# A change to a kernel

A Trainium2 kernel in raw Bass. Each change is traced through the code before it is run; then its result is given, and at the end why.

## The inputs

From the reference program:

~~~python
D_MODEL = 1024
BATCH = 1
SEQ = 512
DEPTH = 2
DEC_BATCH = 1
DEC_SEQ = 32
PAST_LEN = 256
CHUNK = 64
Q_BLOCK = 128
HEAD_DIM = 64
N_DIFF_HEADS = D_MODEL // 256
N_SB_HEADS = D_MODEL // 128
N_FOX_HEADS = D_MODEL // HEAD_DIM
DIFF_W = N_DIFF_HEADS * 2 * HEAD_DIM
SB_W = N_SB_HEADS * HEAD_DIM
FOX_W = N_FOX_HEADS * HEAD_DIM
ROPE_DIM = HEAD_DIM // 4
ROPE_THETA = 500000.0
N_EXPERTS = 16
N_GROUPS = 4
EXPERTS_PER_GROUP = N_EXPERTS // N_GROUPS
TOP_K = 2
D_EXPERT = D_MODEL // 2
N_EVEN = (DEPTH + 1) // 2
N_ODD = DEPTH // 2
FORGET_BIAS_INIT = 3.0
EPS = 1e-6
kernel_name = 'hybrid_stream_diff_sb_fox_moe_step'
_drawn_inputs = setup_inputs
def setup_inputs(seed: int = 0) -> dict:
    key = jax.random.key(seed)
    ks = iter(jax.random.split(key, 40))
    def nrm(shape, scale=1.0):
        return jax.random.normal(next(ks), shape, jnp.float32) * scale
    D = D_MODEL
    return {
        'x_prompt': nrm((BATCH, SEQ, D)),
        'x_sample': nrm((DEC_BATCH, DEC_SEQ, D)),
        'c_prompt': nrm((BATCH, D)),
        'c_sample': nrm((DEC_BATCH, D)),
        'cache_diff_k': nrm((N_EVEN, DEC_BATCH, PAST_LEN, N_DIFF_HEADS, 2 * HEAD_DIM)),
        'cache_diff_v': nrm((N_EVEN, DEC_BATCH, PAST_LEN, N_DIFF_HEADS, 2 * HEAD_DIM)),
        'cache_sb_k': nrm((N_EVEN, DEC_BATCH, PAST_LEN, N_SB_HEADS, HEAD_DIM)),
        'cache_sb_v': nrm((N_EVEN, DEC_BATCH, PAST_LEN, N_SB_HEADS, HEAD_DIM)),
        'cache_fox_k': nrm((N_ODD, DEC_BATCH, PAST_LEN, N_FOX_HEADS, HEAD_DIM)),
        'cache_fox_v': nrm((N_ODD, DEC_BATCH, PAST_LEN, N_FOX_HEADS, HEAD_DIM)),
        'cache_fox_logf': jax.nn.log_sigmoid(FORGET_BIAS_INIT + nrm((N_ODD, DEC_BATCH, PAST_LEN, N_FOX_HEADS))),
        'w_ada': nrm((DEPTH, D, 6 * D), 0.5 * D ** -0.5),
        'b_ada': nrm((DEPTH, 6 * D), 0.02),
        'norm_mix': 1.0 + nrm((DEPTH, D), 0.02),
        'norm_ffn': 1.0 + nrm((DEPTH, D), 0.02),
        'w_in_even': nrm((N_EVEN, D, 3 * DIFF_W + 3 * SB_W), D ** -0.5),
        'w_out_even': nrm((N_EVEN, DIFF_W + SB_W, D), (DIFF_W + SB_W) ** -0.5),
        'diff_lq1': nrm((N_EVEN, HEAD_DIM), 0.1),
        'diff_lk1': nrm((N_EVEN, HEAD_DIM), 0.1),
        'diff_lq2': nrm((N_EVEN, HEAD_DIM), 0.1),
        'diff_lk2': nrm((N_EVEN, HEAD_DIM), 0.1),
        'diff_subln': 1.0 + nrm((N_EVEN, 2 * HEAD_DIM), 0.02),
        'w_in_odd': nrm((N_ODD, D, 3 * FOX_W + N_FOX_HEADS), D ** -0.5),
        'b_forget': FORGET_BIAS_INIT + nrm((N_ODD, N_FOX_HEADS), 0.1),
        'w_out_odd': nrm((N_ODD, FOX_W, D), FOX_W ** -0.5),
        'w_router': nrm((D, N_EXPERTS), D ** -0.5),
        'b_router': nrm((N_EXPERTS,), 0.01),
        'w_gate': nrm((DEPTH, N_EXPERTS, D, D_EXPERT), D ** -0.5),
        'w_up': nrm((DEPTH, N_EXPERTS, D, D_EXPERT), D ** -0.5),
        'w_down': nrm((DEPTH, N_EXPERTS, D_EXPERT, D), D_EXPERT ** -0.5),
        'norm_final': 1.0 + nrm((D,), 0.02),
    }
def setup_inputs(seed=0):
    import zlib
    import numpy as np
    out = dict(_drawn_inputs(seed))
    spreads = {}
    factors = {}
    for name, (base, spread) in spreads.items():
        noise = np.random.default_rng([zlib.crc32(name.encode()), seed]).standard_normal(out[name].shape)
        drawn = base * np.exp(spread * noise) if base else spread * noise
        out[name] = __import__('jax').numpy.asarray(drawn.astype(out[name].dtype))
    for name, factor in factors.items():
        out[name] = (out[name] * factor).astype(out[name].dtype)
    return out
~~~

## The kernel

This version passes the check below. Parts that the changes do not touch are left out, as marked.

~~~python
from contextlib import ExitStack
import numpy as np
import concourse.bass as bass
from concourse import mybir
F32 = mybir.dt.float32
F32R = mybir.dt.float32r
BF16 = mybir.dt.bfloat16
I32 = mybir.dt.int32
ALU = mybir.AluOpType
ACT = mybir.ActivationFunctionType
X = mybir.AxisListType.X
P = 128
D = 1024
KD = D // P
SEQ, DEC, PAST = 512, 32, 256
NT = SEQ // P
TILES = NT + 1
TOK = SEQ + DEC
HD = 64
N_DIFF, N_SB, N_FOX = D // 256, D // 128, D // HD
QKV = 3 * D
CB = 512
NE, NG, EPG = 16, 4, 4
DE = D // 2
KE = DE // P
# ... lines 26 to 30 left out
HT_LEN = KD * TOK + P - DEC
def rows(t):
    return P if t < NT else DEC
def group(t):
    return 0 if t < NT else 1
# ... lines 36 to 48 left out
def encoder_step(nc, a, out, rope_dram):
    ctx = ExitStack()
    with ctx:
# ... lines 52 to 61 left out
        def r32(ap):
            return bass.AP(tensor=rounded[ap.tensor.name], offset=ap.offset, ap=ap.ap)
# ... lines 64 to 69 left out
        hT_flat = sb_both("hT", [P, HT_LEN])
        arena = sb_both("arena", [P, TILES * QKV])
        ring = sb_both("ring", [P, 3, KD * CB])
        bc_at = -(-nc.sbuf_base // 32) * 32
        bc = sb("bc", [P, 4, 2, D])
# ... lines 75 to 78 left out
        G1, A2, B2, G2 = range(4)
# ... lines 80 to 117 left out
        bank = [ctx.enter_context(nc.psum_tensor(f"bank{i}", [P, 512], F32)) for i in range(8)]
        hT = hT_flat[:, 0:KD * TOK].rearrange("p (k c) -> p k c", k=KD)
        hT2_flat = work[:, 0:HT_LEN]
# ... lines 121 to 200 left out
        def rest_sync(sp):
# ... lines 202 to 211 left out
            sp.dma_start(rope[0:DEC, NT, :, :].rearrange("p a b -> p (a b)"),
                         rope_dram[SEQ:TOK, :]).then_inc(g["load_rope"], 16)
            sp.dma_start(logf[:, 4:6, :], a["cache_fox_logf"][0, 0].rearrange("(t p) h -> p t h", p=P)).then_inc(g["load_rope"], 16)
        AD = sems("ada", "w0", "w1", "bias", "mv", "row", "spread", "shift", "stored", "mix", "ffn", "out")
# ... lines 216 to 224 left out
        def ada_bias(sp, l, c, b):
            sp.wait_ge(AD["stored"], 16 * c)
            sp.dma_start(ada_row[:, :], a["b_ada"][l, bass.ds(b * CB, CB)].partition_broadcast(2)).then_inc(AD["bias"], 16)
        def ada_store_before(sp, l, c, b):
            sp.wait_ge(AD["row"], c)
            sp.dma_start(mod_rows[l, :, bass.ds((b - 1) * CB, CB)], ada_row[:, :]).then_inc(AD["stored"], 16)
# ... lines 231 to 255 left out
        def ada_sync(sp):
            for c in range(4):
# ... lines 258 to 264 left out
                if c == 2:
                    sp.dma_start(pre_row, a["b_ada"][0, 0:4 * CB].partition_broadcast(2)).then_inc(AD["bias"], 64)
# ... lines 267 to 275 left out
        def norm_load(sp, l):
            sp.dma_start(normg, a["norm_mix"][l, :].partition_broadcast(P)).then_inc(AD["mix"], 16)
# ... lines 278 to 283 left out
        def ada_pe(pe):
            pe.sem_inc(AD["w0"], 48)
            pe.sem_inc(AD["w1"], 48)
# ... lines 287 to 310 left out
        def ada_act(act):
# ... lines 312 to 315 left out
            for c in range(2):
                for grp in range(2):
                    n = (P, DEC)[grp]
                    act.wait_ge(AD["spread"], 2 * c + grp + 1)
                    act.activation(mod1[0:n, 0, grp, CB * c:CB * c + CB], spread_bank(c, grp)[0:n, :], ACT.Copy).then_inc(AD["shift"], 1)
            act.wait_ge(g["load_rest"], 64)
            act.activation(r32(wf[:, 0, :]), wf[:, 1, :], ACT.Copy).then_inc(g["const"], 1)
            phase_end("act", act)
        def ada_dve(dve):
            def gain(c):
                for grp in range(2):
                    n = (P, DEC)[grp]
                    dve.wait_ge(AD["spread"], 2 * c + grp + 1)
                    cc = slice(CB * (c - 2), CB * (c - 1))
# ... lines 330 to 333 left out
            for c in range(4):
                dve.wait_ge(AD["mv"], 2 * c + 2)
                dve.wait_ge(AD["bias"], 64)
                ada_rows(dve, pre_row[:, CB * c:CB * c + CB], bank[c]).then_inc(AD["row"], 1)
            dve.wait_ge(AD["mix"], 16)
# ... lines 339 to 353 left out
        TILE_ORDER = (NT, 0, 1, 2, 3)
# ... lines 355 to 367 left out
        def row_gains(dve, l):
            s, o = NORM, 2 * l
            dve.wait_ge(AD["mix"], 16 + 80 * l)
            for grp in range(2):
                scale = scale_shift(f"norm_mix{l}", NT * grp)[0]
                dve.scalar_tensor_tensor(out=scale, in0=scale, scalar=1.0, in1=normg[0:(P, DEC)[grp], :],
                                         op0=ALU.add, op1=ALU.mult).then_inc(s["gain"], 1)
            dve.wait_ge(s["gain"], 2 * o + 2)
        def row_scale(dve, l, j):
# ... lines 377 to 379 left out
            dve.scalar_tensor_tensor(out=h_rows[0:r, t, :], in0=x[0:r, t, :], scalar=rstd[0:r, t:t + 1],
                                     in1=scale_shift(f"norm_mix{l}", t)[0], op0=ALU.mult, op1=ALU.mult).then_inc(s["scaled"], 1)
# ... lines 382 to 391 left out
        def row_high(act, l, j):
            s, o = NORM, 2 * l
            for half in range(2):
                act.wait_ge(s["tr"], 10 * o + 2 * j + half + 1)
                act.activation(r32(row_part(hT, j, half)), row_turned(j, half), ACT.Copy).then_inc(s["ev_a"], 1)
# ... lines 397 to 458 left out
        def split_product(acc, rows_hi, rows_lo, w_hi, w_lo, first, last):
            nc.tensor.matmul(acc, rows_hi, w_hi, start=first, stop=False)
            nc.tensor.matmul(acc, rows_hi, w_lo, start=False, stop=False)
            return nc.tensor.matmul(acc, rows_lo, w_hi, start=False, stop=last)
        def tile_cols(flat, k, t):
            c = TOK * k + P * t
            return r32(flat[:, c:c + P])
        NB, BW = 8, 3 * P
# ... lines 467 to 469 left out
        FU = sems("fu", "raw0", "raw1", "hi", "lo", "mm", "smp", "ev_a", "ev_v", "ev_s")
# ... lines 471 to 477 left out
        mix_flat = arena[:, 10624:10624 + HT_LEN]
        mixT = mix_flat[:, 0:KD * TOK].rearrange("p (k c) -> p k c", k=KD)
        def fuse_load(sp, l, b):
            g_b = NB * l + b
            if b >= 1:
                sp.wait_ge(FU["lo"], 4 * g_b)
                sp.wait_ge(FU["smp"], g_b)
            if l == 1:
                w = a["w_in_odd"][0][:, 0:QKV].rearrange("(k p) (s c) -> p k s c", p=P, s=3)
                c0 = P * b
            else:
                w = a["w_in_even"][0][:, 3 * CB * (b // N_DIFF):3 * CB * (b // N_DIFF + 1)].rearrange("(k p) (s c) -> p k s c", p=P, s=3)
                c0 = P * (b % N_DIFF)
            for h in range(2):
                dst = fu_raw[:, 4 * BW * h:4 * BW * (h + 1)].rearrange("p (k s c) -> p k s c", k=4, s=3)
                for k in range(4):
                    sp.dma_start(dst[:, k, :, :], w[:, 4 * h + k, :, c0:c0 + P]).then_inc(FU[f"raw{h}"], 16)
        def fuse_high(act, l, b, q):
            g_b = NB * l + b
            act.wait_ge(FU[f"raw{q // 2}"], 64 * g_b + 64)
            if b >= 2:
                act.wait_ge(FU["mm"], NT * (g_b - 1))
            c = slice(2 * BW * q, 2 * BW * (q + 1))
            act.activation(r32(fu_hi[b % 2][:, c]), fu_raw[:, c], ACT.Copy).then_inc(FU["hi"], 1)
        def fuse_low(dve, l, b, q):
            dve.wait_ge(FU["hi"], 4 * (NB * l + b) + q + 1)
            c = slice(2 * BW * q, 2 * BW * (q + 1))
            dve.tensor_tensor(r32(fu_lo[b % 2][:, c]), fu_raw[:, c], f32(fu_hi[b % 2][:, c]), ALU.subtract).then_inc(FU["lo"], 1)
        def fuse_product(pe, l, n, k0, k1):
# ... lines 507 to 514 left out
            hi, lo = r32(by_row(fu_hi[b % 2])), r32(by_row(fu_lo[b % 2]))
            for k in range(k0, k1):
                if t == 0 and k % 2 == 0:
                    pe.wait_ge(FU["lo"], 4 * (NB * l + b) + k // 2 + 1)
                last = split_product(bank[n % 2][:, 0:BW], tile_cols(hT_flat, k, t), tile_cols(hT2_flat, k, t),
                                     hi[:, k, :], lo[:, k, :], k == 0, k == KD - 1)
            if k1 == KD:
                last.then_inc(FU["mm"], 1)
# ... lines 523 to 532 left out
        def fuse_rows_out(eng, l, n):
# ... lines 534 to 536 left out
            elif t % 2 == 0:
# ... lines 538 to 551 left out
        def fuse_rows_free(eng, l, b):
# ... lines 553 to 556 left out
            elif b - 2 < N_DIFF:
# ... lines 558 to 561 left out
        def fuse_rows_act(act, l, n):
            b, t = n // TILES, n % TILES
            if n < NB * TILES and t in (0, 2):
                act.wait_ge(FU["mm"], NT * (NB * l + b) + t + 1)
                fuse_rows_free(act, l, b)
                act.activation(fu_rows[b % 2][:, t, :], bank[n % 2][:, 0:BW], ACT.Copy).then_inc(FU["ev_a"], 1)
        def fuse_rows_dve(dve, l, n):
            b, t = n // TILES, n % TILES
            if n < NB * TILES and t in (1, 3):
                dve.wait_ge(FU["mm"], NT * (NB * l + b) + t + 1)
                fuse_rows_free(dve, l, b)
# ... lines 573 to 578 stand in the diff
            c = 0
            for src, r in tiles:
                last = nc.tensor.transpose(out_bank[0:np_, c:c + r], src, ident[0:r, 0:r])
                c += r
# ... lines 583 to 587 left out
        F0 = sems("f0", "past0", "past1", "lam", "rope_self", "roped", "tr", "tr_ev", "o_ev")
        DF = sems("df", "s", "m", "e", "self_v", "w", "pt", "pt_ev", "pv", "sq", "ss", "self_a", "rs", "normed")
        SB = sems("sb", "z", "self_a", "e", "sp", "r", "tri", "w", "pv")
        f0_qT = arena[:, 3840:3840 + TOK]
# ... lines 592 to 605 left out
        def even_sync(sp):
# ... lines 607 to 611 left out
            def chunk_rest(c):
                if 4 < c <= 12:
                    ada_store_before(sp, 0, c, c)
                elif c > 12:
# ... lines 616 to 618 left out
                elif c < 16:
# ... lines 620 to 635 left out
        def even_pool(pool):
            heads = lambda n: a["cache_" + n][0, 0].rearrange("(t p) h d -> p t (h d)", p=P)
            def past(i):
                n, c0 = ("diff" if i < N_DIFF else "sb"), P * (i % N_DIFF)
                if i >= 2:
                    pool.wait_ge(F0["tr"], 3 * (i - 2) + 3)
# ... lines 642 to 645 left out
                pool.dma_start(f0_pk[i % 2], heads(n + "_k")[:, :, c0:c0 + P]).then_inc(F0[f"past{i % 2}"], 16)
                pool.dma_start(f0_pv[i % 2], heads(n + "_v")[:, :, c0:c0 + P]).then_inc(F0[f"past{i % 2}"], 16)
            def store(b):
                prompt_rows_out(pool, b)
                sample_rows_out(pool, b)
                if b < N_DIFF:
                    pool.wait_ge(F0["roped"], 2 * b + 2)
# ... lines 653 to 655 left out
                for n, c0 in zip(names, (P, 2 * P)):
                    pool.dma_start(out[n + "_p"][0, 0, :, d, :].rearrange("(t p) h d -> p t (h d)", p=P),
                                 fu_rows[b % 2][:, 0:NT, c0:c0 + P]).then_inc(out_sems[f"kv0_{b % 2}"], 16)
                    pool.dma_start(out[n + "_s"][0, 0, :, d, :].rearrange("p h d -> p (h d)"),
                                 fu_rows[b % 2][0:DEC, NT, c0:c0 + P]).then_inc(out_sems[f"kv0_{b % 2}"], 16)
# ... lines 661 to 684 left out
        def even_pe(pe):
# ... lines 686 to 690 left out
            def turn_q_k(i):
                if i >= 1:
                    unit_free(TILES * i - 2)
                if i < N_DIFF:
                    pe.wait_ge(F0["roped"], 2 * i + 1)
                else:
                    prompt_rows_out(pe, i)
                for n in range(2):
                    transpose_to(fx_bank(TILES * i, n), [(fu_rows[i % 2][:, t, P * n:P * n + P], P) for t in range(NT)],
                                 P).then_inc(F0["tr"], 1)
            def turn_rest(i):
                if i < N_DIFF:
                    pe.wait_ge(F0["roped"], 2 * i + 2)
                else:
                    sample_rows_out(pe, i)
                pe.wait_ge(F0[f"past{i % 2}"], 32 * (i // 2) + 32)
# ... lines 707 to 709 left out
                transpose_to(bank[7], [(f0_pk[i % 2][:, 0, :], P), (f0_pk[i % 2][:, 1, :], P), (new[0:DEC, NT, P:2 * P], DEC),
                                       (new[0:DEC, NT, 0:P], DEC)], P).then_inc(F0["tr"], 1)
            def first(u):
                i, t = u // TILES, u % TILES
                if t == 0:
                    pe.wait_ge(F0["tr_ev"], 3 * i + 3)
# ... lines 716 to 744 left out
            def out_free(u):
                i, t = u // TILES, u % TILES
                if t == 0 and i >= 1:
                    pe.wait_ge(F0["o_ev"], 2 * i)
                elif t == NT:
                    pe.wait_ge(F0["o_ev"], 2 * i + 1)
            def diff_values(u):
                i, t = u // TILES, u % TILES
                r, c0 = rows(t), P * (t % NT)
# ... lines 754 to 806 left out
            def sb_values(u):
# ... lines 808 to 812 left out
                if t < NT:
                    for h in range(2):
                        half, v0 = slice(HD * h, HD * h + HD), 2 * P + HD * h
                        last = nc.tensor.matmul(bank[6][half, P * j:SEQ], new[:, j, v0:v0 + HD], f0_pt[h][:, 0:SEQ - P * j],
                                                start=t == 0, stop=t == NT - 1, skip_group_check=True)
                else:
                    for n in range(3):
                        for h in range(2):
                            half, v0 = slice(HD * h, HD * h + HD), HD * h
# ... lines 822 to 835 left out
            def norm_sum(m):
                pe.wait_ge(DF["sq"], m + 1)
                if m < N_DIFF:
                    pe.wait_ge(F0["tr_ev"], 3 * (m + N_DIFF) + 3)
# ... lines 840 to 849 left out
            for u in range(UNITS):
                i, t = u // TILES, u % TILES
                n = u + TILES + 1
                if t == NT:
                    if i + 1 < NB:
                        turn_q_k(i + 1)
                    second(u)
# ... lines 857 to 864 stand in the diff
                else:
                    first(u + 1)
                    k = 4 if t == 0 else 2
# ... lines 868 to 870 left out
                        fuse_product(pe, 0, n, 0, k)
                    second(u)
                    if t == NT - 1:
# ... lines 874 to 879 stand in the diff
                    elif t == 0:
                        norm_sum(i - N_DIFF)
                    elif t == 1 and i == NB - 1:
                        norm_sum(N_DIFF)
                    elif t == 2:
# ... lines 885 to 892 left out
        def even_act(act):
# ... lines 894 to 958 left out
            def q_out(i):
                act.wait_ge(F0["tr"], 3 * i + 1)
                if i >= 1:
                    scores_done(i)
                act.activation(f0_qT[:, 0:SEQ], fx_bank(TILES * i, 0)[:, :], ACT.Copy, scale=HD ** -0.5).then_inc(F0["tr_ev"], 1)
            def late_out(i):
                act.wait_ge(F0["tr"], 3 * i + 3)
                act.activation(f0_kT[:, SEQ:SEQ + PAST + DEC], bank[7][:, 0:PAST + DEC], ACT.Copy)
                act.activation(f0_qT[:, SEQ:TOK], bank[7][:, PAST + DEC:PAST + 2 * DEC], ACT.Copy,
                               scale=HD ** -0.5).then_inc(F0["tr_ev"], 1)
            def norm_square(m):
                if m < N_DIFF:
                    act.wait_ge(F0["o_ev"], 2 * m + 1)
                    if m >= 1:
                        act.wait_ge(DF["normed"], m)
                    act.activation(df_sq, mixT[:, m, 0:SEQ], ACT.Square).then_inc(DF["sq"], 1)
                else:
                    act.wait_ge(F0["o_ev"], 2 * N_DIFF)
                    act.activation(df_sq_s.rearrange("p (h c) -> p h c", c=DEC), mixT[:, 0:N_DIFF, SEQ:TOK], ACT.Square).then_inc(DF["sq"], 1)
# ... lines 978 to 983 left out
            act.activation(lam[:, 0:2], lam[:, 0:2], ACT.Exp).then_inc(F0["lam"], 1)
# ... lines 985 to 1000 left out
            for u in range(UNITS):
# ... lines 1002 to 1007 left out
                if t < NT:
# ... lines 1009 to 1014 left out
                    elif t == 0 and i == NB - 1:
                        norm_square(N_DIFF)
                    elif t == 1:
# ... lines 1018 to 1026 stand in the diff
                    second(u)
                    if i + 1 < NB:
                        late_out(i + 1)
                    if N_DIFF - 1 <= i < NB - 1:
                        norm_square(i + 1 - N_DIFF)
            phase_end("act", act)
        def even_dve(dve):
# ... lines 1034 to 1040 left out
            def diff_weights(u):
# ... lines 1042 to 1046 left out
                dve.tensor_scalar(small[0:r, o + 5:o + 6], small[0:r, o + 5:o + 6], lam[0:r, 2:3], None, ALU.mult)
                lk.do(dve.tensor_scalar(p[0:r, 0, 0:n], p[0:r, 0, 0:n], small[0:r, o + 4:o + 5], None, ALU.mult))
                dve.scalar_tensor_tensor(out=p[0:r, 0, 0:n], in0=p[0:r, 1, 0:n], scalar=small[0:r, o + 5:o + 6],
                                         in1=p[0:r, 0, 0:n], op0=ALU.mult, op1=ALU.add).then_inc(DF["w"], 1)
# ... lines 1051 to 1063 left out
            def rope_rows(b, t0, nt, r):
# ... lines 1065 to 1070 left out
                rl.step(dve.tensor_tensor(t1, x1, cos, ALU.mult))
                rl.step(dve.tensor_tensor(t2, x2, sin, ALU.mult))
                rl.step(dve.tensor_tensor(t3, x2, cos, ALU.mult))
                rl.do(dve.tensor_tensor(t4, x1, sin, ALU.mult))
                dve.tensor_tensor(x1, t1, t2, ALU.subtract)
                dve.tensor_tensor(x2, t3, t4, ALU.add).then_inc(F0["roped"], 1)
                dve.wait_ge(F0["roped"], 2 * b + 1 + (t0 == NT))
# ... lines 1078 to 1083 left out
            def k_out(i):
                dve.wait_ge(F0["tr"], 3 * i + 2)
# ... lines 1086 to 1090 left out
                dve.tensor_copy(f0_kT[:, 0:SEQ], fx_bank(TILES * i, 1)[:, :]).then_inc(F0["tr_ev"], 1)
            def mixed(i, late):
# ... lines 1093 to 1097 left out
                if late:
                    dve.tensor_copy(mixT[:, i, SEQ:TOK], bank[6][:, 0:DEC]).then_inc(F0["o_ev"], 1)
                else:
                    dve.tensor_copy(mixT[:, i, 0:SEQ], bank[6][:, :]).then_inc(F0["o_ev"], 1)
            def norm_apply(m):
# ... lines 1103 to 1105 left out
                else:
                    o, z = mixT[:, 0:N_DIFF, SEQ:TOK], df_sq_s.rearrange("p (h c) -> p h c", c=DEC)
                dve.scalar_tensor_tensor(out=o, in0=o, scalar=subg[:, :], in1=z, op0=ALU.mult, op1=ALU.mult).then_inc(DF["normed"], 1)
            lk = Link(dve, DF["self_v"])
            rl = Link(dve, F0["rope_self"])
# ... lines 1111 to 1115 left out
            dve.wait_ge(F0["lam"], 1)
# ... lines 1117 to 1136 left out
            for u in range(UNITS):
# ... lines 1138 to 1143 left out
                if t < NT:
# ... lines 1145 to 1151 left out
                        ada_add(dve, ada_chunk(i, 0), bank[7])
                    second(u + 1)
                    if t == 2 and i >= N_DIFF:
# ... lines 1155 to 1163 stand in the diff
                    ada_add(dve, ada_chunk(i, 1), bank[7])
                    mixed(i, False)
                    if i + 1 < NB:
# ... lines 1167 to 1175 left out
        FX = sems("fx", "past0", "past1", "tr", "tr_ev", "s", "m", "e", "p", "pt", "pt_ev", "pv", "o_ev", "self_v")
        fx_qT = [arena[:, 3840 + 1344 * i:3840 + 1344 * i + TOK] for i in range(2)]
        fx_kT = [arena[:, 3840 + 1344 * i + TOK:3840 + 1344 * (i + 1)] for i in range(2)]
# ... lines 1179 to 1182 left out
        fg_y = arena[0:N_FOX, 7552:7552 + TOK]
        fg_e = arena[0:N_FOX, 8096:8096 + TOK]
        fg_logf = arena[0:N_FOX, 8640:8640 + TOK]
# ... lines 1186 to 1188 left out
        def fox_sync(sp):
# ... lines 1190 to 1197 left out
            def store(b):
                prompt_rows_out(sp, NB + b)
                sample_rows_out(sp, NB + b)
                for n, c0 in (("fox_k", P), ("fox_v", 2 * P)):
                    d = slice(2 * b, 2 * b + 2)
                    sp.dma_start(out[n + "_p"][0, 0, :, d, :].rearrange("(t p) h d -> p t (h d)", p=P),
                                 fu_rows[b % 2][:, 0:NT, c0:c0 + P]).then_inc(out_sems[f"kv1_{b % 2}"], 16)
                    sp.dma_start(out[n + "_s"][0, 0, :, d, :].rearrange("p h d -> p (h d)"),
                                 fu_rows[b % 2][0:DEC, NT, c0:c0 + P]).then_inc(out_sems[f"kv1_{b % 2}"], 16)
# ... lines 1207 to 1234 left out
        def fox_pe(pe):
# ... lines 1236 to 1293 left out
            def values(u):
# ... lines 1295 to 1297 left out
                if t == 0 and i >= 1:
                    pe.wait_ge(FX["o_ev"], 2 * i)
                elif t == NT:
                    pe.wait_ge(FX["o_ev"], 2 * i + 1)
                c0 = P * (t % NT)
                tiles = key_tiles(t)
                for n, (j, kr, c) in enumerate(tiles):
                    for h in range(2):
                        half, v0 = slice(HD * h, HD * h + HD), HD * h
                        if j < NT:
                            v = fu_rows[i % 2][:, j, 2 * P + v0:2 * P + v0 + HD]
                        elif j < 6:
# ... lines 1310 to 1312 left out
                        last = nc.tensor.matmul(bank[6][half, c0:c0 + r], v, fx_pt[h][0:kr, r * n:r * n + r],
# ... lines 1314 to 1326 left out
            for u in range(UNITS):
                i, t = u // TILES, u % TILES
                n = u + TILES + 1
                if t == NT:
                    if i + 1 < NB:
                        turn_q_k(i + 1)
                    turn(u)
# ... lines 1334 to 1341 stand in the diff
                else:
                    scores(u + 1)
                    k = 4 if t == 0 else 2
# ... lines 1345 to 1347 left out
                        fuse_product(pe, 1, n, 0, k)
                    turn(u)
                    if t == NT - 1:
# ... lines 1351 to 1356 stand in the diff
                    if t < NT - 1:
                        fuse_product(pe, 1, n, 6, KD)
            phase_end("pe", pe)
        def fox_act(act):
# ... lines 1361 to 1388 left out
            def late_out(i):
                act.wait_ge(FX["tr"], 3 * i + 3)
                act.activation(fx_kT[i % 2][:, SEQ:SEQ + PAST + DEC], bank[7][:, 0:PAST + DEC], ACT.Copy)
                act.activation(fx_qT[i % 2][:, SEQ:TOK], bank[7][:, PAST + DEC:PAST + 2 * DEC], ACT.Copy,
# ... lines 1393 to 1426 left out
            for u in range(UNITS):
# ... lines 1428 to 1432 left out
                    probs(u)
                if t < NT:
                    if i + 2 < NB:
# ... lines 1436 to 1444 stand in the diff
                    turned(u)
                    if i + 1 < NB:
                        late_out(i + 1)
            phase_end("act", act)
        def fox_dve(dve):
# ... lines 1450 to 1456 left out
            def normed(u):
# ... lines 1458 to 1463 left out
                for h in range(2):
                    dve.tensor_scalar(fx_p[u % 2][h][0:r, 0:n], fx_p[u % 2][h][0:r, 0:n], small[0:r, c + h:c + h + 1], None,
                                      ALU.mult).then_inc(FX["p"], 1)
# ... lines 1467 to 1471 left out
            def mixed(i, late):
                dve.wait_ge(FX["pv"], TILES * i + (TILES if late else NT))
                if late:
                    dve.tensor_copy(mixT[:, i, SEQ:TOK], bank[6][:, 0:DEC]).then_inc(FX["o_ev"], 1)
                else:
                    dve.tensor_copy(mixT[:, i, 0:SEQ], bank[6][:, :]).then_inc(FX["o_ev"], 1)
# ... lines 1478 to 1505 left out
            lk.do(dve.tensor_scalar(fg_y[:, SEQ:TOK], bank[6][0:N_FOX, 0:DEC], bf_t[:, :], None, ALU.add))
# ... lines 1507 to 1514 left out
            lk.do(dve.tensor_copy(fg_late[:, PAST:PAST + DEC], fg_logf[:, SEQ:TOK]))
            dve.tensor_tensor_scan(fg_cum[:, 0:SEQ], ones[0:N_FOX, 0:1].to_broadcast([N_FOX, SEQ]), fg_logf[:, 0:SEQ], 0.0,
                                   ALU.mult, ALU.subtract)
            lk.do(dve.tensor_tensor_scan(fg_cum[:, SEQ:SEQ + PAST + DEC], ones[0:N_FOX, 0:1].to_broadcast([N_FOX, PAST + DEC]),
                                         fg_late, 0.0, ALU.mult, ALU.subtract))
# ... lines 1520 to 1528 left out
            for u in range(UNITS):
                i, t = u // TILES, u % TILES
                fuse_rows_dve(dve, 1, u + TILES)
                if t == 0:
                    if i >= 1:
                        mixed(i - 1, True)
                    normed(u)
                if t < NT:
                    maxima(u + 1)
                    if i + 2 < NB:
                        fuse_low(dve, 1, i + 2, t)
# ... lines 1540 to 1548 stand in the diff
                        k_out(i + 1)
                        maxima(u + 1)
            mixed(NB - 1, True)
            phase_end("dve", dve)
# ... lines 1553 to 1598 stand in the diff
                if j in OUT_POOL:
                    pe.wait_ge(s["shifted"], 3 * o + j + 1)
                else:
                    pe.wait_ge(s["shift_v"], 2 * o + j - 2)
                if j >= 1:
                    pe.wait_ge(s["ev_a"], EV_A[o] + j)
                    pe.wait_ge(s["ev_v"], EV_V[o] + j)
                for half in range(2):
                    for k in range(4):
# ... lines 1608 to 1620 stand in the diff
            router_logits(pe, name, TILES - 1).then_inc(RT["logits"], 1)
            phase_end("pe", pe)
        def out_act(act, l):
# ... lines 1624 to 1632 stand in the diff
                act.activation(hT[:, 0:4, cols(OUT_TILES[j])], turned(j, 0), ACT.Copy).then_inc(s["ev_a"], 1)
            for j, t in enumerate(OUT_TILES):
                r = rows(t)
                z = rstd[0:r, t:t + 1]
                act.wait_ge(OUT["add"], 5 * l + j + 1)
# ... lines 1638 to 1645 left out
            phase_end("act", act)
        def turned(j, half):
            return bank[4 + half][:, :].rearrange("p (k c) -> p k c", k=4)[:, :, 0:rows(OUT_TILES[j])]
# ... lines 1649 to 1655 stand in the diff
            for grp in range(2):
                scale = scale_shift(name, NT * grp)[0]
                dve.scalar_tensor_tensor(out=scale, in0=scale, scalar=1.0, in1=normg[0:(P, DEC)[grp], :],
                                         op0=ALU.add, op1=ALU.mult).then_inc(s["gain"], 1)
            dve.wait_ge(AD["out"], 32 * (l + 1))
            dve.wait_ge(s["gain"], 2 * o + 2)
            def evacuate(j):
                dve.wait_ge(s["tr"], 10 * o + 2 * j + 2)
                dve.tensor_copy(hT[:, 4:8, cols(OUT_TILES[j])], turned(j, 1)).then_inc(s["ev_v"], 1)
            for j, t in enumerate(OUT_TILES):
                r, tmp = rows(t), o_tmp[j % 2]
# ... lines 1667 to 1673 stand in the diff
                    evacuate(j - 1)
                dve.wait_ge(s["rstd"], TILES * o + j + 1)
                dve.scalar_tensor_tensor(out=h_rows[0:r, t, :], in0=x[0:r, t, :], scalar=rstd[0:r, t:t + 1],
                                         in1=scale_shift(name, t)[0], op0=ALU.mult, op1=ALU.mult).then_inc(s["scaled"], 1)
# ... lines 1678 to 1682 left out
        def out_pool(pool, l):
            s, o = NORM, 2 * l + 1
            for j in OUT_POOL:
                t = OUT_TILES[j]
# ... lines 1687 to 1690 left out
        MO = sems("mo", "wg0", "wg1", "wu0", "wu1", "wd0", "wd1", "wl0", "wl1", "hi_g", "hi_u", "hi_d", "lo_g", "lo_u", "lo_d",
                  "lop_g", "lop_u", "lop_d", "x", "tx", "xh", "xl", "g", "sg", "u", "a", "at", "ah", "al", "d", "ev", "y", "now_tok", "now_out")
# ... lines 1693 to 1700 left out
        SLAB = KD * CB
        m_low = {"g": ring[:, 0, :], "u": ring[:, 1, :], "d": ring[:, 2, :]}
        m_high = {"g": hT_flat[:, 0:SLAB], "u": work[:, 0:SLAB], "d": arena[:, 10240:10240 + SLAB]}
        def slab_of(c, last_down):
            return "g" if last_down else c
        def piece(v, q):
# ... lines 1707 to 1714 left out
        def split_high(act, c, n, *pieces, last_down=None):
            v = slab_of(c, last_down is not None)
            for q in pieces:
# ... lines 1718 to 1722 left out
                act.activation(r32(piece(m_high[v], q)), piece(m_low[v], q), ACT.Copy).then_inc(MO[f"hi_{c}"], 1)
        def split_low(dve, c, n, *pieces, last_down=False):
# ... lines 1725 to 1764 left out
        def route_act(act, l):
# ... lines 1766 to 1769 left out
            act.activation(e_rows[:, SEQ:TOK], bank[7][0:NE, 0:DEC], ACT.Exp, scale=-1.0).then_inc(s["e"], 1)
# ... lines 1771 to 1794 left out
        def item_rows_in(pool, n, i):
# ... lines 1796 to 1798 left out
            pool.indirect_dma_start(m_x, None, moe_in, bass.IndirectOffsetOnAxis(now_tok[:, :], 0),
                                    bounds_check=TOK - 1, oob_is_err=False).then_inc(MO["x"], 16)
        def item_rows_out(pool, n, i):
# ... lines 1802 to 1804 left out
            pool.indirect_dma_start(moe_out, bass.IndirectOffsetOnAxis(now_out[:, :], 0), m_y, None,
                                    bounds_check=2 * TOK - 1, oob_is_err=False).then_inc(MO["y"], 16)
        def route_dve(dve, l):
# ... lines 1808 to 1810 left out
            sig, sel, pair, selm, tmp, oh1, oh2, dst = rv(1), rv(2), rv(3, 120), rv(5), rv(6), rv(7), rv(8), rv(13)
# ... lines 1812 to 1911 left out
        def moe_sync(sp, l):
# ... lines 1913 to 1920 left out
            sp.wait_ge(OUT["mm"], 10 * (l + 1))
# ... lines 1922 to 1927 left out
            sp.dma_start(moe_in[SEQ:TOK, :], h_rows[0:DEC, NT, :]).then_inc(RT["h"], 16)
# ... lines 1929 to 1954 left out
            else:
                sp.dma_start(nf, a["norm_final"].partition_broadcast(P)).then_inc(AD["mix"], 16)
# ... lines 1957 to 1959 left out
            for c in range(2):
                sp.dma_start(c_y[NT][c][0:DEC, :], moe_out[TOK * c + SEQ:TOK * (c + 1), :]).then_inc(CO[f"y{NT}"], 16)
# ... lines 1962 to 1964 left out
        def moe_pe(pe, l):
# ... lines 1966 to 1980 left out
            def gate_or_up(c, n):
# ... lines 1982 to 1988 left out
                hi, lo = (r32(v[c].rearrange("p (k c) -> p k c", k=KD)) for v in (m_high, m_low))
# ... lines 1990 to 2002 left out
            def down_before(n, last_down=False):
                pe.wait_ge(s["al"], n)
                hi, lo = (r32(v[slab_of("d", last_down)].rearrange("p (k c) -> p k c", k=KE)) for v in (m_high, m_low))
# ... lines 2006 to 2029 left out
        def moe_act(act, l):
# ... lines 2031 to 2046 left out
            def act_high_before(n):
                act.wait_ge(s["at"], n)
                act.activation(r32(m_ah), bank[6][:, :].rearrange("p (k c) -> p k c", k=KE), ACT.Copy).then_inc(s["ah"], 1)
            def results_before(n, stored):
# ... lines 2051 to 2054 left out
                for h in range(2):
                    act.activation(m_y[:, CB * h:CB * h + CB], bank[4 + h][:, :], ACT.Copy,
                                   scale=slot_gate[:, bass.ds(i, 1)]).then_inc(s["ev"], 1)
# ... lines 2058 to 2086 left out
        def moe_dve(dve, l):
# ... lines 2088 to 2099 left out
            def product(n):
                dve.wait_ge(s["u"], n + 1)
                dve.wait_ge(s["sg"], n + 1)
                dve.wait_ge(s["at"], n)
                dve.tensor_tensor(m_a, bank[3][:, :], m_sg, ALU.mult).then_inc(s["a"], 1)
# ... lines 2105 to 2130 left out
        def moe_pool(pool, l):
# ... lines 2132 to 2143 left out
            def rows_out_before(n):
                pool.wait_ge(MO["ev"], 2 * n)
# ... lines 2146 to 2187 left out
        def final_dve(dve):
            dve.wait_ge(AD["mix"], 96 + 16)
            combine(dve, 1, 0)
            for j, t in enumerate(TILE_ORDER):
# ... lines 2192 to 2195 left out
                dve.scalar_tensor_tensor(out=h_rows[0:r, t, :], in0=x[0:r, t, :], scalar=rstd[0:r, t:t + 1],
                                         in1=nf[0:r, :], op0=ALU.mult, op1=ALU.mult).then_inc(NORM["scaled"], 1)
# ... lines 2198 to 2308 left out
~~~

## The check

Each version is built for the chip and then run in the instruction-level simulator with its race detector on. The run must end, and the outputs must be finite and agree with the reference within bounds. A version can fail by a data race, a semaphore race, a deadlock, NaN or inf, wrong values, a read of memory that it has not written, or a refusal by the build. The simulator fills memory that was never written with NaN and refuses most reads of bytes that still belong to an earlier tile.

## Change 1, to the kernel above

~~~diff
--- before.py
+++ after.py
@@ -573,6 +573,7 @@
                 dve.tensor_copy(fu_rows[b % 2][:, t, :], bank[n % 2][:, 0:BW]).then_inc(FU["ev_v"], 1)
         def sample_bank(b):
             return bank[6] if b == 0 else bank[(TILES * b - 1) % 2]
+        OUT_STEP = (((), (0, 1), (2, 3, 4), (5, 6)), ((), (0, 1), (2, 3, 4), (5, 6)))
         def fx_bank(u, h):
             return bank[2 + 2 * (u % 2) + h]
         def transpose_to(out_bank, tiles, np_):
@@ -857,8 +858,12 @@
                     fuse_product(pe, 0, n, 4, 5)
                     if i + 1 < NB:
                         turn_rest(i + 1)
+                    else:
+                        out_product(pe, 0, 0, 0, OUT_KS[0][2:6])
                     fuse_product(pe, 0, n, 5, 7)
                     values(u)
+                    if i == NB - 1:
+                        out_product(pe, 0, 1, 0, OUT_KS[0][2:6])
                     if i + 1 < NB:
                         first(u + 1)
                     fuse_product(pe, 0, n, 7, KD)
@@ -874,6 +879,9 @@
                         fuse_product(pe, 0, n + 1, 0, 4)
                     else:
                         fuse_product(pe, 0, n, k, 6)
+                    if i == NB - 1 and t == NT - 1:
+                        out_product(pe, 0, 0, 0, OUT_KS[0][0:2])
+                        out_product(pe, 0, 1, 0, OUT_KS[0][0:2])
                     values(u)
                     if t == 0 and i < N_DIFF:
                         ada_matvec(pe, ada_chunk(i, 0), bank[7])
@@ -1018,9 +1026,9 @@
                         norm_scale(i - N_DIFF)
                     elif t == 2 and i == NB - 1:
                         norm_scale(N_DIFF)
-                    if i == NB - 1 and t >= 2:
-                        out_high(act, 0, 2 * t - 4)
-                        out_high(act, 0, 2 * t - 3)
+                    if i == NB - 1:
+                        for n in OUT_STEP[0][t]:
+                            out_high(act, 0, n)
                 else:
                     if i + 1 < NB:
                         q_out(i + 1)
@@ -1155,9 +1163,9 @@
                         norm_apply(i - N_DIFF)
                     elif t == 3 and i == NB - 1:
                         norm_apply(N_DIFF)
-                    if i == NB - 1 and t >= 2:
-                        out_low(dve, 0, 2 * t - 4)
-                        out_low(dve, 0, 2 * t - 3)
+                    if i == NB - 1:
+                        for n in OUT_STEP[0][t]:
+                            out_low(dve, 0, n)
                 else:
                     if i + 1 < N_DIFF:
                         rope_sample(i + 1)
@@ -1334,8 +1342,12 @@
                     fuse_product(pe, 1, n, 4, 5)
                     if i + 1 < NB:
                         turn_rest(i + 1)
+                    else:
+                        out_product(pe, 1, 0, 0, OUT_KS[1][4:6])
                     fuse_product(pe, 1, n, 5, 7)
                     values(u)
+                    if i == NB - 1:
+                        out_product(pe, 1, 1, 0, OUT_KS[1][2:6])
                     if i + 1 < NB:
                         scores(u + 1)
                     fuse_product(pe, 1, n, 7, KD)
@@ -1351,6 +1363,9 @@
                         fuse_product(pe, 1, n + 1, 0, 4)
                     else:
                         fuse_product(pe, 1, n, k, 6)
+                    if i == NB - 1 and t == NT - 1:
+                        out_product(pe, 1, 0, 0, OUT_KS[1][0:4])
+                        out_product(pe, 1, 1, 0, OUT_KS[1][0:2])
                     values(u)
                     if t == 1:
                         ada_matvec(pe, i + 16, bank[7])
@@ -1436,9 +1451,9 @@
                         fuse_high(act, 1, i + 2, t)
                     probs(u + 1)
                     turned(u)
-                    if i == NB - 1 and t >= 2:
-                        out_high(act, 1, 2 * t - 4)
-                        out_high(act, 1, 2 * t - 3)
+                    if i == NB - 1:
+                        for n in OUT_STEP[1][t]:
+                            out_high(act, 1, n)
                 else:
                     if i + 1 < NB:
                         q_out(i + 1)
@@ -1540,9 +1555,9 @@
                     if t == 3:
                         ada_add(dve, i + 16, bank[7])
                     normed(u + 1)
-                    if i == NB - 1 and t >= 2:
-                        out_low(dve, 1, 2 * t - 4)
-                        out_low(dve, 1, 2 * t - 3)
+                    if i == NB - 1:
+                        for n in OUT_STEP[1][t]:
+                            out_low(dve, 1, n)
                 else:
                     mixed(i, False)
                     if i + 1 < NB:
@@ -1553,46 +1568,59 @@
         OUT = sems("outp", "w0", "w1", "hi", "lo", "mm", "ev", "add")
         out_hi = [ring[:, 2, :], arena[:, 5120:5120 + KD * CB]]
         o_tmp = [arena[:, 10240 + D * i:10240 + D * (i + 1)] for i in range(2)]
-        OUT_TILES = TILE_ORDER
+        OUT_TILES = (0, 1, NT, 2, 3)
         OUT_POOL = (0, 1, 2)
-        def out_quarter(i):
-            q = i % 4
-            if 4 <= i < 8:
-                c0, c1 = 2 * TOK * q + (P - DEC if q else 0), min(2 * TOK * (q + 1) + P - DEC, KD * TOK)
-                return hT2_flat[:, c0:c1], hT_flat[:, c0:c1], mix_flat[:, c0:c1]
-            n, c = (0 if i < 4 else 1), slice(2 * CB * q, 2 * CB * (q + 1))
-            return out_hi[n][:, c], ring[:, 1 - n, c], ring[:, 1 - n, c]
+        W0, MIX, W1 = ([(c, q) for q in range(4)] for c in ("w0", "mix", "w1"))
+        OUT_PIECES = (W0 + [MIX[2], MIX[0], MIX[1], MIX[3]] + W1, W0 + MIX + W1)
+        def out_piece(piece):
+            c, q = piece
+            if c == "mix":
+                cc = slice(2 * TOK * q, 2 * TOK * (q + 1))
+                return hT2_flat[:, cc], hT_flat[:, cc], mix_flat[:, cc]
+            n, cc = (0 if c == "w0" else 1), slice(2 * CB * q, 2 * CB * (q + 1))
+            return out_hi[n][:, cc], ring[:, 1 - n, cc], ring[:, 1 - n, cc]
+        def out_split(l, *pieces):
+            return 12 * l + max(OUT_PIECES[l].index(v) for v in pieces) + 1
         def out_load_block(sp, l, n):
             sp.wait_ge(FU["mm"], NT * NB * (l + 1))
             sp.dma_start(ring[:, 1 - n, :].rearrange("p (k c) -> p k c", k=KD),
                          a["w_out_even" if l == 0 else "w_out_odd"][0][:, CB * n:CB * n + CB].rearrange("(k p) c -> p k c", p=P)
                          ).then_inc(OUT[f"w{n}"], 16)
         def out_high(act, l, i):
-            hi, low, whole = out_quarter(i)
-            if not 4 <= i < 8:
-                act.wait_ge(OUT[f"w{i // 8}"], 16 * l + 16)
+            c, q = OUT_PIECES[l][i]
+            hi, low, whole = out_piece((c, q))
+            if c != "mix":
+                act.wait_ge(OUT[c], 16 * l + 16)
+            elif q < 3:
+                act.wait_ge((F0, FX)[l]["o_ev"], 2 * (NB - 2))
+                if l == 0 and q < 2:
+                    act.wait_ge(DF["normed"], N_DIFF + 1)
             act.activation(r32(hi), whole, ACT.Copy).then_inc(OUT["hi"], 1)
         def out_low(dve, l, i):
-            hi, low, whole = out_quarter(i)
+            hi, low, whole = out_piece(OUT_PIECES[l][i])
             dve.wait_ge(OUT["hi"], 12 * l + i + 1)
             dve.tensor_tensor(r32(low), whole, f32(hi), ALU.subtract).then_inc(OUT["lo"], 1)
+        def out_product(pe, l, j, n, ks):
+            t = OUT_TILES[j]
+            hi, lo = (r32(v.rearrange("p (k c) -> p k c", k=KD)) for v in (out_hi[n], ring[:, 1 - n, :]))
+            if j >= 2:
+                pe.wait_ge(OUT["ev"], 10 * l + 2 * (j - 2) + n + 1)
+            for k in ks:
+                if j < 2:
+                    pe.wait_ge(OUT["lo"], out_split(l, (f"w{n}", k // 2), ("mix", k // 2)))
+                elif k == 0 and n == 0:
+                    pe.wait_ge(OUT["lo"], out_split(l, *W0, *MIX))
+                last = split_product(bank[2 * n + j % 2][:, :], tile_cols(hT2_flat, k, t), tile_cols(hT_flat, k, t),
+                                     hi[:, k, :], lo[:, k, :], k == OUT_KS[l][0], k == KD - 1)
+            if ks[-1] == KD - 1:
+                last.then_inc(OUT["mm"], 1)
+        OUT_KS = ((4, 5, 0, 1, 2, 3, 6, 7), (0, 1, 2, 3, 4, 5, 6, 7))
         def kv_stored(eng, l):
             for n in range(2):
                 eng.wait_ge(out_sems[f"kv{l}_{n}"], 16 * 2 * NB)
         def out_pe(pe, l):
             s, o = NORM, 2 * l + 1
             name = f"norm_ffn{l}"
-            def product(j, n):
-                t = OUT_TILES[j]
-                hi, lo = (r32(v.rearrange("p (k c) -> p k c", k=KD)) for v in (out_hi[n], ring[:, 1 - n, :]))
-                if j >= 2:
-                    pe.wait_ge(OUT["ev"], 10 * l + 2 * (j - 2) + n + 1)
-                for k in range(KD):
-                    if j == 0 and k % 2 == 0:
-                        pe.wait_ge(OUT["lo"], 12 * l + (4, 8)[n] + k // 2 + 1)
-                    last = split_product(bank[2 * (j % 2) + n][:, :], tile_cols(hT2_flat, k, t), tile_cols(hT_flat, k, t),
-                                         hi[:, k, :], lo[:, k, :], k == 0, k == KD - 1)
-                last.then_inc(OUT["mm"], 1)
             def turn(j):
                 t = OUT_TILES[j]
                 r = rows(t)
@@ -1608,13 +1636,14 @@
                         d0 = P * (4 * half + k)
                         last = nc.tensor.transpose(bank[4 + half][:, P * k:P * k + r], h_rows[0:r, t, d0:d0 + P], ident[0:r, 0:r])
                     last.then_inc(s["tr"], 1)
-            product(0, 0)
-            product(0, 1)
+            for j in range(2):
+                out_product(pe, l, j, 0, OUT_KS[l][6:])
+            out_product(pe, l, 0, 1, OUT_KS[l])
             for j in range(1, TILES):
-                product(j, 0)
                 if j >= 2:
+                    out_product(pe, l, j, 0, OUT_KS[l])
                     router_logits(pe, name, j - 2)
-                product(j, 1)
+                out_product(pe, l, j, 1, OUT_KS[l])
                 turn(j - 1)
             router_logits(pe, name, TILES - 2)
             turn(TILES - 1)
@@ -1624,9 +1653,7 @@
             s, o = NORM, 2 * l + 1
             act.preload_act_table_set("natural_log_exp_and_others")
             act.activation(r32(hT2_flat[:, KD * TOK:HT_LEN]), ones[:, 0:P - DEC], ACT.Copy)
-            for i in range(4, 8):
-                out_high(act, l, i)
-            for i in range(8, 12):
+            for i in range(7, 12):
                 out_high(act, l, i)
             def evacuate(j):
                 act.wait_ge(s["tr"], 10 * o + 2 * j + 1)
@@ -1649,7 +1676,7 @@
         def out_dve(dve, l):
             s, o = NORM, 2 * l + 1
             name = f"norm_ffn{l}"
-            for i in range(4, 12):
+            for i in range(7, 12):
                 out_low(dve, l, i)
             kv_stored(dve, l)
             dve.wait_ge(AD["ffn"], 112 * (l + 1))
@@ -1667,7 +1694,7 @@
                 for n in range(2):
                     c = slice(CB * n, CB * n + CB)
                     dve.wait_ge(OUT["mm"], 10 * l + 2 * j + n + 1)
-                    dve.tensor_tensor(tmp[0:r, c], bank[2 * (j % 2) + n][0:r, :], bc[0:r, G1, group(t), c], ALU.mult).then_inc(OUT["ev"], 1)
+                    dve.tensor_tensor(tmp[0:r, c], bank[2 * n + j % 2][0:r, :], bc[0:r, G1, group(t), c], ALU.mult).then_inc(OUT["ev"], 1)
                 dve.wait_ge(OUT["ev"], 10 * l + 2 * j + 2)
                 dve.tensor_tensor(x[0:r, t, :], x[0:r, t, :], tmp[0:r, :], ALU.add).then_inc(OUT["add"], 1)
                 if j >= 1:
~~~

### Trace

1. The hunks in order.
- `OUT_STEP`: pieces (), (0,1), (2,3,4), (5,6) for t = 0..3.
- `even_pe`, i = 7, t = NT: `out_product(0,0,0,[0,1,2,3])` before `values`, `out_product(0,1,0,…)` after; banks 0, 1.
- `even_pe`, t = 3: k = 4, 5 for j = 0, 1, before `values`.
- `even_act`, `even_dve`: seven `out_high`/`out_low` in place of four; `OUT["hi"]`, `OUT["lo"]`.
- `fox_pe`: t = 3 issues j0 k0..3 and j1 k0,1; t = 4 issues j0 k4,5 and j1 k2..5.
- `fox_act`, `fox_dve`: as in layer 0.
- `OUT_TILES` becomes (0,1,NT,2,3); `out_piece`, `out_split`, `out_high` with new waits, `out_product` on `bank[2*n + j%2]`, `OUT_KS`.
- `out_pe`, `out_act`, `out_dve`: remaining k, pieces 7..11, the new bank index.

2. Piece order. Layer 0: indices 0-3 w0, 4 = mix2, 5 = mix0, 6 = mix1, 7 = mix3, 8-11 w1. Layer 1: 4..7 = mix0..3. Piece mix q covers columns 1088q..1088(q+1), chunks k = 2q, 2q+1. Twelve increments per layer remain, so the `12*l` bases hold.

3. Is `mixT` complete when a mix piece is split early? `o_ev` rises twice per i; `wait_ge(o_ev, 12)` means chunks 0..5 are fully copied, late part included. That covers q = 0, 1, 2. In layer 0, chunks 0..3 are also rescaled by `norm_apply`: `DF["normed"] >= 5`. `norm_apply(N_DIFF)` stands at t = 3, i = 7 on DVE, before the `out_low` loop of t = 3. ACT's pieces 5, 6 wait for it at t = 3; piece 4 (mix2, t = 2) does not need it. Mix3 stays in the out phase. The data dependence is met.

4. Deadlock at t = 3, layer 0? PE waits `lo >= out_split(("w0",2),("mix",2))` = 5, produced by DVE at t = 2 after ACT's piece 4, which needs only `o_ev >= 12`, reached in i = 6. No dependence on `values(38)`. At t = 4, k = 0,1 need lo 6 and k = 2,3 need lo 7, from DVE at t = 3. DVE at t = 3 runs `second(u+1)`, `norm_apply(4)`, then waits hi 6, 7. `norm_apply(4)` needs `norm_scale(4)` at ACT t = 2, which needs `norm_sum(4)` at PE t = 1. ACT at t = 3 reaches pieces 5, 6 before `second(39)` of t = NT; PE issues `second(39)` before the product. No cycle appears in the printed lines.

5. Deadlock, layer 1? PE at t = 3, after `scores(39)` and `turn(38)`, waits lo up to 12+6 (k = 2,3 need mix1, index 5). Index 5 is split at t = 3: ACT runs `probs(39)`, `turned(38)`, then `out_high` 5, 6; DVE runs `maxima(39)`, `ada_add`, `normed(39)`, then `out_low` 5. These need `scores(39)` and `turn(38)`, both issued already. `ada_matvec` for t = 1 lies earlier. If `normed(39)` overwrote nothing that `values(38)` gates, the chain closes; its waits are left out, and its buffer `fx_p[39 % 2]` was last read by `turn(37)`, which precedes. At t = 4, k = 4,5 need 12+7, same DVE step. The chain resolves.

6. Are `hT2_flat` and `hT_flat` free when the mix pieces overwrite them at i = 7, t = 2? Their readers are the fuse matmuls. `fuse_product(pe, l, n, …)` with n = u + 6 is past 40 from u = 34 on; its guard is left out. ACT's piece 0 waits `OUT["w0"]`, whose DMA followed `sp.wait_ge(FU["mm"], NT*NB*(l+1))`, so all prompt fuse matmuls have completed. The sample product (`FU["smp"]`) of block 7 may also read these buffers; its lines are left out. Block 7's sample rows feed `turn_rest(7)` via `sample_rows_out`, whose transposes ACT awaits in `late_out(7)` with `tr >= 24` at i = 6. That wait precedes ACT's pieces, and DVE's write waits on `hi`. In layer 1 the forget logits are consumed before the loop. The overwrite is ordered.

7. Are banks 0 and 1 free for the early products? Their last readers are `fuse_rows_act` (t = 0, 2) and `fuse_rows_dve` (t = 1, 3) for b = 7, n = 35..38, and the sample evacuation from `sample_bank(7)` = bank[34 % 2] = bank 0. In DVE's loop n = u + 5, so these copies are issued during i = 6. `turn_q_k(7)` waits `prompt_rows_out(pe, 7)` and `turn_rest(7)` waits `sample_rows_out` in layer 0, on PE itself. PE's wait on `lo` also follows both ACT and DVE streams. Attention uses banks 2..7, so accumulation groups left open in banks 0 and 1 meet no other `start`.

8. Start and stop flags. Layer 0, j0 n0: k = 4 (start), 5, 0..3, then 6, 7 (stop at 7). j1 likewise in bank 1. Layer 1 starts at k = 0. Every k appears once: j0 0..3, 4..5, 6..7; j1 0..1, 2..5, 6..7. The two groups sit in different banks, which the Trainium skill's PSUM page allows, since `first_mm` clears only its own bank.

9. Order of `OUT["mm"]` increments in `out_pe`. First loop: j = 0, n = 0 ends at k = 7 and increments to 1; j = 1, n = 0 ends at k = 7 and increments to 2. Then (0,1) gives 3, (1,1) gives 4, (2,0) gives 5, (2,1) gives 6. The consumer is unchanged: `dve.wait_ge(OUT["mm"], 10*l + 2*j + n + 1)`. For j = 0, n = 1 it waits for 2 and reads `bank[2*1 + 0]` = bank 2. Value 2 is now posted by (1,0), which wrote bank 1. The product (0,1) into bank 2 starts only after that, gated by lo 9..12. Does another DVE wait cover it? Before it DVE runs `out_low` 7..11, `kv_stored`, the `ffn`, `out` and `gain` waits, and `mm >= 1`. None of these depends on (0,1) finishing; PE's last k of (0,1) needs lo 12 from DVE, which orders PE after DVE and not the reverse. So DVE's read of bank 2 is unordered against 24 matmuls writing bank 2. For j = 1, n = 0 it waits 3 (satisfied by a later product, safe), and for j = 1, n = 1 it waits 4, correct. One read is exposed, already in layer 0.

10. Is the wait itself ambiguous? All `mm` increments come from PE matmuls, which complete in program order by the Trainium skill's TensorE page, so value 2 always comes from the same instruction. The fault is a missing order on PSUM bank 2, not an ambiguous semaphore.

11. Remaining places. For j ≥ 2, `ev >= 10l + 2(j-2) + n + 1` names the read of (j-2, n), same bank `2n + j%2`; correct. The removed overlap of `P - DEC` columns: sample tile j = 2 reads 96 columns into chunk k+1 and waits lo ≥ 8 at k = 0; with order 4, 5, 0 the wait comes at the third k, but PE has already waited lo 12 for j = 0. The pad of `hT2_flat` is written by ACT before piece 7. `OUT_POOL` shift waits go by j; their bodies use `OUT_TILES[j]`.

12. Weighing. No deadlock shows in the attention phases, and the early accesses are ordered. The first certain fault is step 9: DVE reads bank 2 for (j = 0, n = 1) on `mm >= 2` while product (0,1) posts 3. It is unordered on every schedule, so the race detector should flag it before any output comparison; wrong values would follow only if it went unflagged. The forecast is a data race on PSUM.

Verdict before the run: it fails with a data race (chance of passing: 3 in 100).

### Result

The version failed with a data race.

~~~text
PsumBankConflict: PSUM bank conflict (core 0): DVE READ(bank2) and the earlier PE WRITE(bank2) both use PSUM bank 2, partitions 0-31, and nothing orders them: the earlier instruction is PE instruction #2170 and engine DVE is only synchronized with PE instructions through #2149.
Prior Instruction I-3462 :  PE Matmult out=[dt.float32@bank2_set:[[512, 128], [1, 512]]] in=[dt.float32r@arena_r_50_set+8192:[[15360, 128], [1, 512]], dt.float32r@hT_r_49_set+3264:[[4448, 128], [1, 128]]] start_tensor_calc=False stop_tensor_calc=False tile_size=(128, 128) tile_position=(0, 0) 
Current Instruction I-10497 : DVE TensorTensor wait:S[outp_mm]>=2 out=[dt.float32@arena_set+10752:[[15360, 128], [1, 512]]] in=[dt.float32@bank2_set:[[512, 128], [1, 512]], dt.float32@bc_set+512:[[8192, 128], [1, 512]]] op=AluOpType.mult  update:S[outp_ev]++1
~~~

## Trying a fix

Step 9 found this fault: the I-10497 `outp_mm` wait for 2 admits the DVE read of bank 2, while PE I-3462 still belongs to product (0, 1), which posts 3. The repair must number the first four products in issue order: (0,0), (1,0), (0,1), (1,1). Changing the consumer's count keeps the early products.

~~~diff
--- before.py
+++ after.py
@@ -1694,5 +1694,5 @@
                 for n in range(2):
                     c = slice(CB * n, CB * n + CB)
-                    dve.wait_ge(OUT["mm"], 10 * l + 2 * j + n + 1)
+                    dve.wait_ge(OUT["mm"], 10 * l + (2 * n + j if j < 2 else 2 * j + n) + 1)
                     dve.tensor_tensor(tmp[0:r, c], bank[2 * n + j % 2][0:r, :], bc[0:r, G1, group(t), c], ALU.mult).then_inc(OUT["ev"], 1)
                 dve.wait_ge(OUT["ev"], 10 * l + 2 * j + 2)
~~~

The waits become 1, 3, 2, 4 for the first two tiles and stay 5 to 10 after them, in both layers. `out_pe` issues all four products before `turn(0)` and before any `ev` wait, so waiting for 3 closes no cycle. The `ev` order is unchanged. Risk remains in layer 1, not yet reached by the check, and in left-out lines that use `OUT_TILES` or `ring[:, 2, :]`. A pass is likelier than not. Chance of passing: 77 in 100.

The patched version failed with a data race.

~~~text
RaceCondition: Single-core race (core 0)
WRITE(hT) without proper synchronization with prior op READ(hT_r_49) which is PE instruction #2208, but this WRITE is only synchronized with PE instructions through #2205.
Prior Instruction I-3511 :  PE Matmult out=[dt.float32@bank0_set:[[512, 128], [1, 512]]] in=[dt.float32r@ring_r_51_set+10240:[[12288, 128], [1, 512]], dt.float32r@hT_r_49_set+2688:[[4448, 128], [1, 128]]] start_tensor_calc=False stop_tensor_calc=False tile_size=(128, 128) tile_position=(0, 0) 
Current Instruction I-10509 : DVE TensorCopy wait:S[norm_tr]>=12 out=[dt.float32@hT_set+2176:[[4448, 128], [544, 4], [1, 128]]] in=[dt.float32@bank5_set:[[512, 128], [1, 512]]]  update:S[norm_ev_v]++1
~~~

### A second try, on top of the first

The first fault is gone, and one that it hid now shows. DVE I-10509 is `evacuate(0)`: it waits `norm_tr` >= 12, which `turn(0)` supplies, and writes tile 0's columns of chunks 4 to 7 from 2176. PE I-3511 reads `hT_r` 2688 to 2815: 544 * 4 + 512 = 2688, so it is the sample tile's k = 4, whose 128 columns run 96 into chunk 5, over 2720 to 2815. The diff's `OUT_TILES = (0, 1, NT, 2, 3)` put the sample after tile 0, yet `turn(0)` precedes products (2, 0) and (2, 1). Step 11 saw only the read side of that overlap. ACT's evacuation of chunks 0 to 3 has the same slip. `turn(0)` must follow both sample products; that orders both evacuations and keeps the tile order.

~~~diff
--- before.py
+++ after.py
@@ -1640,9 +1640,11 @@
                 out_product(pe, l, j, 0, OUT_KS[l][6:])
             out_product(pe, l, 0, 1, OUT_KS[l])
-            for j in range(1, TILES):
-                if j >= 2:
-                    out_product(pe, l, j, 0, OUT_KS[l])
-                    router_logits(pe, name, j - 2)
+            out_product(pe, l, 1, 1, OUT_KS[l])
+            for j in range(2, TILES):
+                out_product(pe, l, j, 0, OUT_KS[l])
                 out_product(pe, l, j, 1, OUT_KS[l])
+                if j == 2:
+                    turn(0)
+                router_logits(pe, name, j - 2)
                 turn(j - 1)
             router_logits(pe, name, TILES - 2)
~~~

Both evacuations of tile 0 wait for `turn(0)`, which now follows every sample read. Tile 1's columns start at 128, past the 96 overlapped ones. Products (2, 0) and (2, 1) need only `ev` counts 1 and 2 from DVE's j = 0, so no cycle closes, and the `mm` order is unchanged. The risk is in the left-out lines of `router_logits` and the routing, which may depend on the tile order, and in layer 1. Chance of passing: 70 in 100.

The patched version passed the check.

The run confirms the two patches together in both layers in the simulator; the patched version was not run on a chip. They cure both faults and keep the early products and the tile order. `turn(0)` gives up its place ahead of the sample products. `router_logits` for j - 2 = 1 and 2 now also follows products (3, 1) and (4, 1), which neither fault required.

## Why change 1 failed

By the code, a count names a producer only in the producer's issue order; before the change `product(0, 1)` directly followed `product(0, 0)`. A full-width tile read must also be ordered against every overwrite of its overhang; `TILE_ORDER` took the sample first, ahead of tile 0's turn.

On a chip (not run), the early read can take an unfinished sum, and the Trainium skill's "PSUM — Partial Sum Buffer" gives `PSUM_COLLISION` with wrong reads.

The trace in hindsight. The forecast was right. Step 9 decided it by numbering the `OUT["mm"]` increments, and it placed the exposed read in layer 0, where the run found it.

One slip in step 6: "past 40 from u = 34 on". With n = u + 6, n equals 40 at u = 34 and exceeds it from u = 35; the conclusion stands.

Step 11 cleared the sample tile's overhang too early, because it checked the overhang only against the `lo` waits and not against the later evacuation of tile 0. Step 9's "One read is exposed" holds for the PSUM reads only. The first run stopped before this second fault, and the run after the first patch reported it. The 96 overhanging columns feed only rows 32 to 127 of the sample's sums, and DVE's multiply reads `[0:r, :]` with r = 32, so by the printed lines this second race could not change an output; the check refuses the unordered access itself.

Steps 4, 5, 6 and 7 rested partly on left-out lines: the waits of `normed`, the guard of `fuse_product`, the sample product, and the layer 0 DVE index. The first run reached `out_dve` of layer 0 with no earlier report, which clears the layer 0 doubts in the simulator. The pass of the patched version, whose patches leave the attention phases alone, clears those of layer 1 there too.

To carry over. When a change reorders or splits the instructions that increment a counting semaphore, list the increments in their new issue order and recompute every consumer's threshold against the buffer or bank it reads, including waits the diff leaves untouched. When it reorders tiles, check every read that overhangs its tile against every write of the tile it runs into.
